# A change to a kernel

A Trainium2 kernel in raw Bass. Each change is traced through the code before it is run; then its result is given, and at the end why.

## The inputs

From the reference program:

~~~python
D_MODEL = 1024
BATCH = 1
SEQ = 256
DEPTH = 2
GRID_W = 64
CTX_LEN = 256
N_MIXERS = 2
N_ATT_LAYERS = (DEPTH + 1) // 2
N_MLSTM_LAYERS = DEPTH // 2
ATT_HEADS = 8
ATT_KV_HEADS = 2
ATT_GROUP = ATT_HEADS // ATT_KV_HEADS
ATT_HEAD_DIM = D_MODEL // ATT_HEADS
ROPE_PAIRS_PER_AXIS = ATT_HEAD_DIM // 4
ROPE_THETA = 10000.0
Q_BLOCK = 128
MLSTM_HEADS = 4
MLSTM_V_DIM = D_MODEL // MLSTM_HEADS
MLSTM_QK_DIM = MLSTM_V_DIM // 2
MLSTM_CONV_W = 3
MLSTM_CHUNK = 64
D_FF = 2816
N_MOD = 9
DEEPNORM_ALPHA = (2.0 * DEPTH) ** 0.25
DEEPNORM_BETA = (8.0 * DEPTH) ** -0.25
LN_EPS = 1e-5
RMS_EPS = 1e-6
DEPTH_2 = 1
N_HEADS = 8
HEAD_DIM = 64
V_DIM = 2 * HEAD_DIM
QK_WIDTH = N_HEADS * 2 * HEAD_DIM
ATTN_WIDTH = N_HEADS * V_DIM
SUBLN_EPS = 1e-5
LRU_WIDTH = D_MODEL
LRU_BLOCKS = 16
LRU_BLOCK_W = LRU_WIDTH // LRU_BLOCKS
CONV_WIDTH = 4
LRU_C = 8.0
N_GROUPS = 4
EXPERTS_PER_GROUP = 8
N_EXPERTS = N_GROUPS * EXPERTS_PER_GROUP
TOP_K_INNER = 2
EXPERT_FF = 512
ROUTER_BIAS_SCALE = 0.01
def setup_inputs(seed=0):
    out = dict(first_inputs(seed))
    for name, value in second_inputs(seed + 1).items():
        if name != "x":
            out[name + "_2"] = value
    return out
def setup_inputs(seed=0):
    import zlib
    import numpy as np
    out = dict(_drawn_inputs(seed))
    spreads = {}
    factors = {'att_q_gain': 8.0,
     'att_k_gain': 8.0,
     'ml_conv_b': 8.0,
     'ml_norm_g': 8.0,
     'lam_q1_2': 8.0,
     'b_rg_2': 26.897,
     'b_ig_2': 5.445,
     'b_rt_group_2': 15.097,
     'b_rt_expert_2': 9.683,
     'g_ple_2': 6.895}
    for name, (base, spread) in spreads.items():
        noise = np.random.default_rng([zlib.crc32(name.encode()), seed]).standard_normal(out[name].shape)
        drawn = base * np.exp(spread * noise) if base else spread * noise
        out[name] = __import__('jax').numpy.asarray(drawn.astype(out[name].dtype))
    for name, factor in factors.items():
        out[name] = (out[name] * factor).astype(out[name].dtype)
    return out
~~~

## The kernel

This version passes the check below. Parts that the changes do not touch are left out, as marked.

~~~python
from contextlib import ExitStack
import numpy as np
import concourse.bass as bass
from concourse import mybir
P = 128
D = 1024
KD = D // P
SEQ = 256
CTX = 256
TOK = SEQ + CTX
FF = 2816
FFB = FF // P
HALF_A, HALF_B = 12, 10
# ... lines 14 to 21 stand in the diff
ALPHA = (2.0 * 2) ** 0.25
LN_EPS, RMS_EPS, SUBLN_EPS = 1e-5, 1e-6, 1e-5
# ... lines 24 to 26 left out
LAM_INIT = 0.8 - 0.6
LRU_C = 8.0
# ... lines 29 to 36 stand in the diff
FIRST = {}
_n = 0
for _name, _count in PLAN:
    FIRST[_name] = (_n, _n + _count)
# ... lines 41 to 48 left out
VEC_AT = {}
_n = 0
for _name, _count in VECTORS:
    VEC_AT[_name] = _n
# ... lines 53 to 71 left out
class Signal:
    def __init__(self, sem):
        self.sem, self.n = sem, 0
# ... lines 75 to 81 stand in the diff
            return ctx.enter_context(nc.sbuf_tensor(name, shape, dt))
        def sig(name):
            return Signal(ctx.enter_context(nc.semaphore(name)))
        raw = sb("raw", [P, RING, TILE])
        whi = sb("whi", [P, RING, TILE], F32R)
        wlo = sb("wlo", [P, RING, TILE], F32R)
# ... lines 88 to 90 left out
        work = sb("work", [P, 12, TOK])
        tmp = sb("tmp", [P, 4, TOK])
        vec = sb("vec", [P, N_VEC - START_VEC])
        const = sb("const", [P, KEPT_CONST])
        mods = sb("mods", [P, 2, 2, N_MOD, KD])
        ones_one = sb("ones_one", [P, SEQ])
        ratio = sb("ratio", [P, SEQ])
# ... lines 98 to 103 stand in the diff
        def ps(i):
            return bank[i // 2][:, i % 2, :]
# ... lines 106 to 113 left out
        ident = cst("ident", 128)
# ... lines 115 to 118 left out
        lo_done = ctx.enter_context(nc.semaphore("lo_done"))
        tile_used = ctx.enter_context(nc.semaphore("tile_used"))
# ... lines 121 to 164 left out
        def split_next(act, n, slot, turn):
            if isinstance(n, int) and n + RING >= TILES:
                act.wait_ge(tile_used, n + 1)
                return
            split_hi(act, n + RING, slot, turn + 1)
        def plain_splits(act, t0, t1):
            each_tile(act, t0, t1, lambda n, slot, turn, _: split_next(act, n, slot, turn))
        def mm3(pe, out, w_hi, w_lo, x_hi, x_lo, start):
            pe.matmul(out, w_hi, x_hi, start=start, stop=False, skip_group_check=True)
            pe.matmul(out, w_hi, x_lo, start=False, stop=False, skip_group_check=True)
            return pe.matmul(out, w_lo, x_hi, start=False, stop=True, skip_group_check=True)
        def c_unit(pe, n, slot, outs, cols=slice(0, TOK), ready=None, start=True, shared=False):
            tile_ready(pe, n, shared)
            for b in range(2):
                for k in range(KD):
                    if ready is not None and b == 0:
                        ready(k)
                    at = slice(k * 256 + b * P, k * 256 + b * P + P)
                    last = mm3(pe, outs[b], whi[:, slot, at], wlo[:, slot, at],
                               xm[:, 0, k, cols], xm[:, 1, k, cols], start and k == 0)
            last.then_inc(tile_used, 1)
        def t_unit(pe, n, slot, outs, blocks, fresh):
            pe.wait_ge(lo_done, n + 1)
            for t in range(blocks):
                at = slice(t * P, t * P + P)
                for k in range(KD):
                    w = slice(k * 256, k * 256 + 256)
                    start = k == 0 and t % 2 == 0 if fresh else k == 0
                    last = mm3(pe, outs[t], xm[:, 0, k, at], xm[:, 1, k, at],
                               whi[:, slot, w], wlo[:, slot, w], start)
            last.then_inc(tile_used, 1)
        def d_unit(pe, n, slot, outs, xs, first, signal=None, shared=False):
            tile_ready(pe, n, shared)
            def one(kk, ko):
                at = slice(kk * D + ko * P, kk * D + ko * P + P)
                x_hi, x_lo = xs(kk)
                width = x_hi.shape[-1]
# ... lines 202 to 213 left out
            last.then_inc(tile_used, 1)
        def d_outs(width):
# ... lines 216 to 221 stand in the diff
        mean_done, cent, squared, var_step, std_done = (sig("mean_done"), sig("cent"), sig("squared"),
                                                        sig("var_step"), sig("std_done"))
        rstd_done, normed = sig("rstd_done"), sig("normed")
        vlink, slink, tlink = sig("vlink"), sig("slink"), sig("tlink")
        def linked(eng, link):
            def run(ins):
                ins.then_inc(link.sem, 1)
                link.n += 1
                eng.wait_ge(link.sem, link.n)
            return run
        class Modulated:
# ... lines 233 to 236 left out
            def act(self, act):
                for k in range(KD):
                    if k >= 2:
                        act.wait_ge(xm_r.sem, self.r + k - 1)
                    for s in range(self.s):
                        at = slice(s * SEQ, s * SEQ + SEQ)
                        nc.scalar.activation(tmp[:, k % 2, at], h[:, k, at], ACT.Identity,
                                             bias=mod(self.layer, self.part, s, k),
                                             scale=mod(self.layer, self.part + 1, s, k)).then_inc(xm_f.sem, 1)
            def dve(self, dve):
                w = slice(0, self.width)
                for k in range(KD):
                    dve.wait_ge(xm_f.sem, self.f + self.s * (k + 1))
                    nc.vector.tensor_copy(xm[:, 0, k, w], tmp[:, k % 2, w]).then_inc(xm_h.sem, 1)
                    dve.wait_ge(xm_h.sem, self.h + k + 1)
                    nc.vector.tensor_tensor(xm[:, 1, k, w], tmp[:, k % 2, w], xm[:, 0, k, w].bitcast(F32),
                                            ALU.subtract).then_inc(xm_r.sem, 1)
# ... lines 254 to 353 left out
        def stage(t0, t1, tensor, vector, scalar):
            with nc.Block(no_gpsimd_drain=True) as block:
                @block.sync
                def _(sp):
                    load_tiles(sp, min(t0 + 2 * RING, TILES), min(t1 + 2 * RING, TILES))
                @block.gpsimd
                def _(pool):
                    split_lo(pool, min(t0 + RING, TILES), min(t1 + RING, TILES))
                @block.scalar
                def _(act):
                    scalar(act)
                @block.vector
                def _(dve):
                    vector(dve)
                @block.tensor
                def _(pe):
                    tensor(pe)
        params_in, silu_c_done, ada_used, row_done = sig("params_in"), sig("silu_c_done"), sig("ada_used"), sig("row_done")
        rows_out, rows_in, turned, masks_done = sig("rows_out"), sig("rows_in"), sig("turned"), sig("masks_done")
        start_vec = tmp[:, 3, 0:START_VEC]
        rows = work[:, :, :].rearrange("p a b -> p (a b)").rearrange("p (g n) -> p g n", g=2)
        with nc.Block(no_gpsimd_drain=True) as block:
            @block.sync
            def _(sp):
                for slot in range(RING):
                    sp.dma_start(raw[:, slot, :], stream[slot]).then_inc(landed[slot], 16)
                with sp.Fori(1, ADA_TILES // RING) as i:
                    for slot in range(RING):
                        sp.wait_ge(ada_used.sem, (i - 1) * RING + slot + 1)
                        sp.dma_start(raw[:, slot, :], stream[i * RING + slot]).then_inc(landed[slot], 16)
                for slot in range(RING):
                    sp.wait_ge(ada_used.sem, ADA_TILES - RING + slot + 1)
                    sp.dma_start(raw[:, slot, :], stream[ADA_TILES + slot]).then_inc(landed[slot], 16)
                for slot in range(RING):
                    sp.wait_ge(lo_done, slot + 1)
                    sp.dma_start(raw[:, slot, :], stream[ADA_TILES + RING + slot]).then_inc(landed[slot], 16)
# ... lines 390 to 394 left out
            def _(act):
                act.dma_start(start_vec, vec_d[:, 0:START_VEC]).then_inc(params_in.sem, 16)
                act.wait_ge(params_in.sem, 16)
                nc.scalar.activation(silu_c[:, :, :].rearrange("p k s -> p (k s)"), start_vec[:, 0:16], ACT.Silu)\
                    .then_inc(silu_c_done.sem, 1)
                act.dma_start(vec[:, :], vec_d[:, START_VEC:N_VEC]).then_inc(params_in.sem, 16)
                act.dma_start(const[:, :], const_d[:, 0:KEPT_CONST]).then_inc(params_in.sem, 16)
                act.dma_start(h[:, :, :], x_d).then_inc(params_in.sem, 16)
                for g in range(ADA_TILES // ADA_GROUP):
# ... lines 404 to 411 stand in the diff
                    nc.scalar.copy(whi[:, n, :], raw[:, n, :]).then_inc(hi_done, 1)
            @block.vector
            def _(dve):
# ... lines 415 to 439 stand in the diff
                def ada(g, slot):
# ... lines 441 to 450 left out
                with pe.Fori(1, ADA_TILES // RING) as i:
                    for slot in range(RING):
                        turn16 = i * 16 + 16
# ... lines 454 to 462 stand in the diff
            mx = Modulated(layer, part, width)
            w = slice(0, width)
            parts = []
# ... lines 466 to 474 left out
            def tensor(pe):
                for i, (g0, g1, d1, ag, hf, hh, hr, rs) in enumerate(parts):
# ... lines 477 to 481 left out
                    if i == 1:
                        pe.wait_ge(res.sem, parts[0][-1].r + KD * parts[0][-1].s)
# ... lines 484 to 488 left out
                    for d in range(g1, d1):
                        pe.wait_ge(hid_r.sem, hr + (g1 - g0))
# ... lines 491 to 507 left out
            def vector(dve):
                mx.dve(dve)
                dve.wait_ge(xm_a.sem, mx.a + KD)
                for i, (g0, g1, d1, ag, hf, hh, hr, rs) in enumerate(parts):
                    if i == 1:
                        dve.wait_ge(tile_used, parts[0][2])
                    def up(n, slot, turn, u, ag=ag, hf=hf, hh=hh, hr=hr):
# ... lines 515 to 518 left out
                        at = slice(u, u + 1) if isinstance(u, int) else bass.ds(u, 1)
# ... lines 520 to 522 left out
                        nc.vector.tensor_tensor(hid[:, 1, at, w], work[:, 3 + slot:4 + slot, w],
                                                hid[:, 0, at, w].bitcast(F32), ALU.subtract).then_inc(hid_r.sem, 1)
                    each_tile(dve, g0, g1, up)
                    if i == 1:
                        dve.wait_ge(res.sem, parts[0][-1].r + KD * parts[0][-1].s)
# ... lines 528 to 535 left out
        v_of = [hid[:, a, 10:12, :].rearrange("p a b -> p (a b)").rearrange("p (t c) -> p t c", t=4) for a in range(2)]
        rope = work[:, 10:12, :].rearrange("p a b -> p (a b)")[:, 0:2 * SEQ + 128]
        sq_done, rms_done, head_f, swapped, rope_in = (sig("sq_done"), sig("rms_done"), sig("head_f"), sig("swapped"),
                                                       sig("rope_in"))
        head_std, head_r = sig("head_std"), sig("head_r")
        def attention_in():
            t0, t1 = FIRST["att_in"]
# ... lines 543 to 559 stand in the diff
                        if j >= 1:
                            pe.wait_ge(head_std.sem, b_std + j)
# ... lines 562 to 567 stand in the diff
                        pe.wait_ge(rope_in.sem, 16)
# ... lines 569 to 574 left out
            def scalar(act):
# ... lines 576 to 587 stand in the diff
                        nc.scalar.activation(work[:, 2:4, :], pair(2)[:, :, :], ACT.Sqrt, bias=eps[:, 1:2], scale=1.0 / P)\
                            .then_inc(head_std.sem, 1)
            def vector(dve):
# ... lines 591 to 593 left out
                for u in range(5):
                    gain = v("q_gain") if u < 4 else v("k_gain")
                    dst = [q_of[a][:, 2 * u:2 * u + 2, :] if u < 4 else k_of[a] for a in range(2)]
# ... lines 597 to 609 left out
                    for b in range(2):
                        run(nc.vector.tensor_tensor(work[:, 4 + b, 0:SEQ], work[:, 7, b * 256:b * 256 + 256],
                                                    work[:, 6, b * 256:b * 256 + 256], ALU.add))
# ... lines 613 to 619 stand in the diff
            stage(t0, t1, tensor, vector, scalar)
        row_max, exp_done, prob_done, prob_t, prob_s, pv_done, o_done = (
            sig("row_max"), sig("exp_done"), sig("prob_done"), sig("prob_t"), sig("prob_s"), sig("pv_done"), sig("o_done"))
        score_done = sig("score_done")
        def attention_core():
            items = [(hd, s) for hd in range(8) for s in range(2)]
            n_items = len(items)
# ... lines 627 to 633 stand in the diff
                hd, s = items[i]
# ... lines 635 to 638 left out
                for q in range(2):
                    at = slice(s * SEQ + q * P, s * SEQ + q * P + P)
# ... lines 641 to 643 left out
            def tensor(pe):
                scores(pe, 0)
# ... lines 646 to 651 stand in the diff
                        if i >= 1:
                            pe.wait_ge(prob_s.sem, b_ps + i)
                        for b in range(k0, k1):
                            for q in range(2):
                                at = (b - k0) * 256 + q * P
# ... lines 657 to 673 stand in the diff
                return [xm[:, a, 6:8, :].rearrange("p a b -> p (a b)") for a in range(2)]
            def scalar(act):
                for i, (hd, s) in enumerate(items):
# ... lines 677 to 680 left out
                    for q in range(2):
                        nc.scalar.activation(work[:, 2 * (i % 2) + q, kk], ps(2 * (i % 2) + q)[:, kk], ACT.Exp,
# ... lines 683 to 688 stand in the diff
                    s = items[i][1]
# ... lines 690 to 696 left out
                for i, (hd, s) in enumerate(items):
# ... lines 698 to 706 left out
                        .then_inc(prob_done.sem, 1)
# ... lines 708 to 735 stand in the diff
                           d == t0, d_block if d == t1 - 1 else None)
                ln.pe(pe)
            def scalar(act):
                plain_splits(act, t0, t1)
# ... lines 740 to 749 stand in the diff
        flat_hid = [hid[:, a, :, :].rearrange("p a b -> p (a b)") for a in range(2)]
        mk = [flat_hid[a][:, 0:4 * TOK].rearrange("p (h t) -> p h t", h=4) for a in range(2)]
        mv = [flat_hid[a][:, 4 * TOK:12 * TOK].rearrange("p (t c) -> p t c", t=4) for a in range(2)]
        q_raw = work[:, 0:2, :].rearrange("p a b -> p (a b)").rearrange("p (h t) -> p h t", h=4)
        o_gate = work[:, 2:6, :].rearrange("p a b -> p (a b)").rearrange("p (k t) -> p k t", k=KD)
# ... lines 755 to 758 left out
        def mlstm_in():
# ... lines 760 to 805 left out
            def vector(dve):
# ... lines 807 to 830 left out
                for j in range(4):
# ... lines 832 to 853 left out
                    if j < 2:
                        dve.wait_ge(conv_act.sem, j + 1)
                        dst = [mk[a][:, 2 * j:2 * j + 2, :] for a in range(2)]
                        run(nc.vector.tensor_copy(dst[0], work[:, 8:10, :]))
                        run(nc.vector.tensor_tensor(dst[1], work[:, 8:10, :], dst[0].bitcast(F32), ALU.subtract))
                for j in range(4):
                    u = 5 + j
                    dve.wait_ge(tile_used, t0 + u + 1)
                    vv = pair(u % 4)[:, :, :].rearrange("p a (t c) -> p (a t) c", c=256)
                    dst = [mv[a][:, :, j * 256:j * 256 + 256] for a in range(2)]
                    run(nc.vector.tensor_copy(dst[0], vv))
                    nc.vector.tensor_tensor(dst[1], vv, dst[0].bitcast(F32), ALU.subtract).then_inc(ml_evac.sem, 1)
            stage(t0, t1, tensor, vector, scalar)
        cols_turned, spread, ml_args, ml_exp, ml_prob, ml_turned, ml_split, ml_num, ml_var, ml_std, ml_hn, ml_hnt, ml_out = (
            sig(n) for n in ("cols_turned", "spread", "ml_args", "ml_exp", "ml_prob", "ml_turned", "ml_split", "ml_num",
# ... lines 869 to 878 stand in the diff
            gcol = tmp[:, 3, 0:256]
            def row(hd, back):
                return hd + 32 * back
            def tensor(pe):
# ... lines 883 to 887 left out
                def front(i):
                    hd, t = items[i]
# ... lines 890 to 898 left out
                    at = slice(t * P, t * P + P)
                    mm3(pe, ps(i % 2), mq[0][:, hd, at], mq[1][:, hd, at], mk[0][:, hd, :], mk[1][:, hd, :], True)\
                        .then_inc(score_done.sem, 1)
                def middle(i):
                    pe.wait_ge(ml_prob.sem, i + 1)
                    if i >= 1:
                        pe.wait_ge(ml_split.sem, i)
# ... lines 906 to 919 stand in the diff
                    pe.wait_ge(ml_hn.sem, i + 1)
                    if i >= 1:
                        pe.wait_ge(ml_out.sem, i)
                    for b in range(2):
                        last = pe.transpose(ps(7)[:, b * P:b * P + P], tmp[:, 0, b * P:b * P + P], ident)
                    last.then_inc(ml_hnt.sem, 1)
                front(0)
# ... lines 927 to 932 stand in the diff
                back_end(n_items - 1)
            def scalar(act):
                act.dma_start(tmp[0:GATE_ROWS, 1:3, :].rearrange("p a b -> p (a b)"),
                              const_d[0:GATE_ROWS, CONST_AT["select"]:CONST_AT["slots"]]).then_inc(select_in.sem, 16)
                act.wait_ge(cols_ready.sem, 1)
                for i in range(n_items + 1):
                    if i < n_items:
                        hd, t = items[i]
# ... lines 941 to 945 left out
                    if i >= 1:
# ... lines 947 to 952 stand in the diff
                run(nc.vector.tensor_tensor(mq[1], q_raw, mq[0].bitcast(F32), ALU.subtract))
# ... lines 954 to 957 left out
                def args(i):
                    hd, t = items[i]
                    dve.wait_ge(spread.sem, hd + 1)
# ... lines 961 to 967 left out
                def probs(i):
                    hd, t = items[i]
# ... lines 970 to 983 left out
                    nc.vector.scalar_tensor_tensor(out=work[:, 8, :], in0=work[:, 8, :], scalar=small[:, 4:5],
                                                   in1=work[:, 9, :], op0=ALU.mult, op1=ALU.add).then_inc(ml_prob.sem, 1)
                def split(i):
                    dve.wait_ge(ml_turned.sem, i + 1)
                    if i >= 1:
                        dve.wait_ge(ml_num.sem, i)
# ... lines 990 to 996 stand in the diff
                    dve.wait_ge(ml_std.sem, i + 1)
# ... lines 998 to 1000 left out
                    nc.vector.tensor_scalar(tmp[:, 0, 0:256], num, small[:, 18:19], small[:, 21:22], ALU.subtract, ALU.mult)\
                        .then_inc(ml_hn.sem, 1)
                def gated(i):
                    hd, t = items[i]
# ... lines 1005 to 1012 left out
                    last.then_inc(ml_out.sem, 1)
                args(0)
                for i in range(n_items):
                    probs(i)
                    if i + 1 < n_items:
                        args(i + 1)
                    split(i)
                    if i >= 1:
# ... lines 1021 to 1027 stand in the diff
        r8 = work[:, 4:8, :].rearrange("p a b -> p (a b)").rearrange("p (k t) -> p k t", k=KD)
        i8 = work[:, 8:12, :].rearrange("p a b -> p (a b)").rearrange("p (k t) -> p k t", k=KD)
        t8 = tmp[:, :, :].rearrange("p a b -> p (a b)").rearrange("p (k t) -> p k t", k=KD)
# ... lines 1031 to 1037 left out
        def lru_in():
            t0, t1 = FIRST["lru_in"]
            rms = RmsNorm("g_mix")
            def tensor(pe):
# ... lines 1042 to 1050 left out
                pe.wait_ge(lo_done, n + 1)
                for kb in range(KD):
# ... lines 1053 to 1055 left out
                    for g in range(2):
                        at = slice((2 * kb + g) * P, (2 * kb + g) * P + P)
# ... lines 1058 to 1271 left out
                def output(i):
                    dve.wait_ge(s["df_std"], i + 1)
                    run(nc.vector.reciprocal(ratio[:, :], sq_buf[:, :]))
                    nc.vector.scalar_tensor_tensor(out=h[:, i, spare], in0=ps(5)[:, 0:256], scalar=sub_gain,
                                                   in1=ratio[:, :], op0=ALU.mult, op1=ALU.mult).then_inc(s["df_out"], 1)
# ... lines 1277 to 1351 left out
        before = work[:, 11, 0:P]
# ... lines 1353 to 1765 left out
        def ple():
# ... lines 1767 to 1779 left out
            def scalar(act):
# ... lines 1781 to 1783 left out
                for u in range(4):
                    n = t0 + 1 + u
                    split_next(act, n, n % RING, (n + ADA_TILES) // RING)
                    act.wait_ge(tile_used, n + 1)
                    nc.scalar.activation(g8[:, 2 * u:2 * u + 2, :],
                                         ps(u).rearrange("p (a b) -> p a b", a=2), ACT.Sigmoid).then_inc(ple_gate.sem, 1)
            def vector(dve):
# ... lines 1791 to 1796 left out
                for k in range(KD):
# ... lines 1798 to 1800 left out
                    nc.vector.tensor_tensor(h[:, k, lat], h[:, k, lat], g8[:, k, :], ALU.add).then_inc(res.sem, 1)
            stage(t0, t1, tensor, vector, scalar)
        def last_norm():
            rms = RmsNorm("g_final")
            def scalar(act):
                rms.act(act)
                act.wait_ge(out_ready.sem, 1)
                act.dma_start(out_d, work[:, 0:KD, lat]).then_inc(out_sent.sem, 16)
# ... lines 1809 to 1812 left out
            stage(TILES, TILES, rms.pe, vector, scalar)
# ... lines 1814 to 1825 stand in the diff
        diff_attention()
# ... lines 1827 to 1835 left out
def pack_stream(a):
    out = np.zeros((ADA_TILES + TILES, P, TILE), np.float32)
    n = 0
    def add(tile):
# ... lines 1840 to 1842 left out
    def columns(w, first=0, count=None):
        for c in range(first, first + (count or w.shape[1] // 256)):
            add(column_tile(w, slice(c * 256, c * 256 + 256)))
# ... lines 1846 to 1848 left out
    def gate_up(w_gate, w_up, j):
        at = slice(j * P, j * P + P)
        add(column_tile(np.concatenate([w_gate[:, at], w_up[:, at]], axis=1), slice(0, 256)))
    def ffn(w_in, w_out):
        for first, count in ((0, HALF_A), (HALF_A, HALF_B)):
            for j in range(first, first + count):
# ... lines 1855 to 1864 stand in the diff
    w = a["ml_w_in"][0]
    gates = np.zeros((D, 256), np.float32)
    gates[:, 0:4], gates[:, 32:36] = w[:, 3072:3076], w[:, 3080:3084]
    gates[:, 128:132], gates[:, 160:164] = w[:, 3076:3080], w[:, 3084:3088]
    columns(gates)
    columns(w, 2, 2)
# ... lines 1871 to 1876 stand in the diff
    columns(w, 12, 4)
    columns(w, 16, 4)
    block = np.zeros((P, KD, 2, P), np.float32)
    for g, name in enumerate(("w_rg_2", "w_ig_2")):
        for b in range(16):
            at = slice(b % 2 * 64, b % 2 * 64 + 64)
# ... lines 1883 to 1917 left out
    parts = {
        "c": np.stack([a["c"][0], a["c_ctx"]], 1).reshape(KD, P, 2).transpose(1, 0, 2).reshape(P, 16),
        "ada_b": blocks(a["ada_b"]), "ln_g": blocks(a["ln_g"]), "ln_b": blocks(a["ln_b"]),
        "q_gain": blocks(a["att_q_gain"]), "k_gain": blocks(a["att_k_gain"]),
        "ml_conv_w": blocks(a["ml_conv_w"]), "ml_conv_b": blocks(a["ml_conv_b"]), "ml_norm_g": blocks(a["ml_norm_g"]),
        "gate_b": gates(a["ml_gate_b"][0]),
# ... lines 1924 to 1930 left out
def pack_constants():
# ... lines 1932 to 1937 left out
    for hd in range(4):
        select[hd, hd], select[32 + hd, 4 + hd] = 1.0, 1.0
    parts = {
# ... lines 1941 to 1946 left out
def kernel(**inputs):
# ... lines 1948 to 1950 left out
    arrays = {
# ... lines 1952 to 1954 left out
        "x_t": np.ascontiguousarray(np.concatenate([a["x"][0], a["ctx"][0]]).T.reshape(KD, P, TOK).transpose(1, 0, 2)),
        "p_t": np.ascontiguousarray(a["p_2"][0, 0].T.reshape(2, P, SEQ).transpose(1, 0, 2)),
# ... lines 1957 to 1965 stand in the diff
~~~

## The check

Each version is built for the chip and then run in the instruction-level simulator with its race detector on. The run must end, and the outputs must be finite and agree with the reference within bounds. A version can fail by a data race, a semaphore race, a deadlock, NaN or inf, wrong values, a read of memory that it has not written, or a refusal by the build. The simulator fills memory that was never written with NaN and refuses most reads of bytes that still belong to an earlier tile. The race detector takes semaphore waits and drains, with what follows from them, as order. Queue order serves between TensorE's matmuls and transposes, except in the row-tile case below; on another engine it does not order a compute instruction's write after an earlier compute instruction's read, whatever the distance. It also counts as data races, when nothing orders them, two engines on one PSUM bank and 32-partition quadrant, reads included; two matmuls from different row tiles of one tiling mode into one bank and quadrant; and two Pool instructions in which different Q7 cores both read or both write the same 16 partitions, the cores being counted from each operand's start partition. A wait on an engine's compute instruction covers its earlier compute instructions. Most reads of SBUF or PSUM bytes last written under another tensor's name are refused, padding included.

## Change 1, to the kernel above

~~~diff
--- before.py
+++ after.py
@@ -14,8 +14,9 @@
 TILE = 2048
 RING = 3
 N_MOD = 9
-ADA_TILES = 2 * N_MOD * D // 256
 ADA_GROUP = 12
+ADA_TILES = 2 * ADA_GROUP
+LATE_GROUPS = 4
 EXPERTS, GROUPS, PER_GROUP, EFF = 32, 4, 8, 512
 FEW = 128
 FFN_TILES = FFB + FFB // 2
@@ -29,8 +30,8 @@
 MASKED = -1e30
 GELU_C = (2.0 / np.pi) ** 0.5
 PLAN = [
-    ("ffn00", FFN_TILES), ("att_in", 6), ("att_out", 4), ("ffn01", FFN_TILES),
-    ("ffn10", FFN_TILES), ("ml_in", 13), ("ml_out", 4), ("ffn11", FFN_TILES),
+    ("ffn00", FFN_TILES), ("att_in", 6 + ADA_GROUP), ("att_core", 2 * ADA_GROUP), ("att_out", 4), ("ffn01", FFN_TILES),
+    ("ffn10", FFN_TILES), ("ml_in", 13), ("ml_core", ADA_GROUP), ("ml_out", 4), ("ffn11", FFN_TILES),
     ("lru_in", 9), ("qkv", 12), ("gates_ab", 8), ("lru_br", 4), ("attn_br", 4), ("w_out", 4),
     ("router", 1), ("experts", EXPERTS * 6), ("ple", 5),
 ]
@@ -75,7 +76,7 @@
     def take(self, k):
         self.n += k
         return self.n - k
-def program(nc, stream, vec_d, const_d, x_d, p_d, ada_d, out_d):
+def program(nc, stream, vec_d, const_d, x_d, p_d, ada_d, late_d, out_d):
     ctx = ExitStack()
     with ctx:
         def sb(name, shape, dt=F32):
@@ -98,6 +99,7 @@
         sq_buf = sb("sq_buf", [P, SEQ])
         eps = sb("eps", [P, 3])
         silu_c = sb("silu_c", [P, KD, 2])
+        split_c = sb("split_c", [P, KD, 4], F32R)
         small = sb("small", [P, 64])
         idx8 = sb("idx8", [P, 2, 2, 8], U32)
         bank = [ctx.enter_context(nc.psum_tensor(f"bank{i}", [P, 2, 512], F32)) for i in range(4)]
@@ -216,6 +218,61 @@
             if width == TOK:
                 return [ps(ko) for ko in range(KD)]
             return [ps(4 + ko // 2)[:, ko % 2 * SEQ:ko % 2 * SEQ + SEQ] for ko in range(KD)]
+        late_copied, late_stored, late_in, late_sum, late_added = (
+            sig(n) for n in ("late_copied", "late_stored", "late_in", "late_sum", "late_added"))
+        def late_unit(pe, n, i, out):
+            if i >= 1:
+                pe.wait_ge(late_copied.sem, i)
+            pe.wait_ge(lo_done, n + 1)
+            for k in range(KD):
+                at = slice(k * 256, k * 256 + 256)
+                for w in (whi, wlo):
+                    last = pe.matmul(out[0:4, 0:256], split_c[:, k, :], w[:, n % RING, at],
+                                     start=(k == 0 and w is whi), stop=(k == KD - 1 and w is wlo))
+            last.then_inc(tile_used, 1)
+        def late_rows(act, n, i, out, buffers):
+            act.wait_ge(tile_used, n + 1)
+            if i >= 2:
+                act.wait_ge(late_stored.sem, 16 * (i - 1))
+            b = slice(i % 2 * 256, i % 2 * 256 + 256)
+            nc.scalar.copy(buffers[0:4, b], out[0:4, 0:256]).then_inc(late_copied.sem, 1)
+            split_next(act, n, n % RING, (n + ADA_TILES) // RING)
+            act.wait_ge(late_copied.sem, i + 1)
+            j = i % ADA_GROUP
+            act.dma_start(late_d[i // ADA_GROUP, :, j * 256:j * 256 + 256], buffers[0:4, b]).then_inc(late_stored.sem, 16)
+        def late_back(act, g0, g1, dst):
+            act.wait_ge(late_stored.sem, 16 * ADA_GROUP * g1)
+            act.dma_start(dst.rearrange("p (g c) -> p g c", c=P),
+                          late_d[g0:g1].rearrange("g r (l p) -> (r l) g p", p=P)).then_inc(late_in.sem, 16)
+        def late_turn(pe, groups, src):
+            pe.wait_ge(late_in.sem, late_in.take(16) + 16)
+            for g in range(groups):
+                for half in range(2):
+                    last = pe.matmul(ps(7)[:, g * 48:g * 48 + 48], src[:, g * P:g * P + P],
+                                     ident[0:96, half * 48:half * 48 + 48], start=(half == 0), stop=(half == 1),
+                                     skip_group_check=True)
+            last.then_inc(late_sum.sem, 1)
+        def adjust(run, layer, parts):
+            for s in range(2):
+                for part in parts:
+                    m = mods[:, s, layer, part]
+                    if part % 3 == 1:
+                        run(nc.vector.tensor_scalar(m, m, 1.0, None, ALU.add))
+                    if part in (2, 8):
+                        run(nc.vector.tensor_scalar(m, m, 0.5, None, ALU.mult))
+        def late_add(dve, run, g0, g1):
+            n = late_sum.take(1)
+            dve.wait_ge(late_sum.sem, n + 1)
+            sums = ps(7)[:, 0:48 * (g1 - g0)].rearrange("p (g s l) -> p g s l", s=2, l=24)
+            for s in range(2):
+                m = mods[:, s].rearrange("p l m k -> p (l m k)")[:, 48 + 24 * g0:48 + 24 * g1]\
+                    .rearrange("p (g l) -> p g l", l=24)
+                last = nc.vector.tensor_tensor(m, m, sums[:, :, s, :], ALU.add)
+                if s == 0:
+                    run(last)
+            last.then_inc(late_added.sem, 1)
+            dve.wait_ge(late_added.sem, n + 1)
+            return n + 1
         xm_f, xm_h, xm_r, xm_a = sig("xm_f"), sig("xm_h"), sig("xm_r"), sig("xm_a")
         act_gate, hid_f, hid_h, hid_r = sig("act_gate"), sig("hid_f"), sig("hid_h"), sig("hid_r")
         d_block, res = sig("d_block"), sig("res")
@@ -404,8 +461,8 @@
                     act.wait_ge(row_done.sem, ADA_GROUP * (g + 1))
                     act.dma_start(ada_d[:, g * 3072:(g + 1) * 3072], rows[0:2, g % 2, :]).then_inc(rows_out.sem, 16)
                     act.wait_ge(rows_out.sem, 16 * (g + 1))
-                act.dma_start(tmp[0:96, 0, 0:384].rearrange("r (q p) -> r q p", q=3),
-                              ada_d.rearrange("s (l p) -> (s l) p", p=P).rearrange("(q r) p -> r q p", r=96))\
+                act.dma_start(tmp[0:96, 0, 0:P],
+                              ada_d.rearrange("s (l p) -> (s l) p", p=P))\
                     .then_inc(rows_in.sem, 16)
                 for n in range(RING):
                     act.wait_ge(landed[n], 16 * (ADA_TILES // RING) + 16)
@@ -415,25 +472,25 @@
                 nc.vector.memset(eps[:, 0:1], LN_EPS)
                 nc.vector.memset(eps[:, 1:2], RMS_EPS)
                 nc.vector.memset(eps[:, 2:3], 1.0)
+                run = linked(dve, vlink)
+                dve.wait_ge(silu_c_done.sem, 1)
+                run(nc.vector.tensor_copy(split_c[:, :, 0:2], silu_c[:, :, :]))
+                run(nc.vector.tensor_tensor(split_c[:, :, 2:4], silu_c[:, :, :], split_c[:, :, 0:2].bitcast(F32),
+                                            ALU.subtract))
+                for s in range(2):
+                    run(nc.vector.tensor_copy(mods[:, s].rearrange("p l m k -> p (l m k)"),
+                                              start_vec[:, VEC_AT["ada_b"]:VEC_AT["ada_b"] + 144]))
                 for g in range(ADA_TILES // ADA_GROUP):
-                    if g >= 2:
-                        dve.wait_ge(rows_out.sem, 16 * (g - 1))
                     with dve.Fori(0, ADA_GROUP // RING) as i:
                         for slot in range(RING):
                             dve.wait_ge(ada_used.sem, i * RING + (g * ADA_GROUP + slot + 1))
                             nc.vector.tensor_copy(rows[0:2, g % 2, bass.ds(i * (RING * 256) + slot * 256, 256)],
                                                   ps(slot)[0:2, 0:256]).then_inc(row_done.sem, 1)
                 dve.wait_ge(turned.sem, 1)
-                run = linked(dve, vlink)
-                ada_b = start_vec[:, VEC_AT["ada_b"]:VEC_AT["ada_b"] + 144]
                 for s in range(2):
-                    m = mods[:, s].rearrange("p l m k -> p (l m k)")
-                    run(nc.vector.tensor_tensor(m, ps(3)[:, s * 144:s * 144 + 144], ada_b, ALU.add))
-                    for layer in range(2):
-                        for part in (1, 4, 7):
-                            run(nc.vector.tensor_scalar(mods[:, s, layer, part], mods[:, s, layer, part], 1.0, None, ALU.add))
-                        for part in (2, 8):
-                            run(nc.vector.tensor_scalar(mods[:, s, layer, part], mods[:, s, layer, part], 0.5, None, ALU.mult))
+                    m = mods[:, s, 0].rearrange("p m k -> p (m k)")[:, 0:48]
+                    run(nc.vector.tensor_tensor(m, m, ps(3)[:, s * 48:s * 48 + 48], ALU.add))
+                adjust(run, 0, range(6))
             @block.tensor
             def _(pe):
                 pe.wait_ge(silu_c_done.sem, 1)
@@ -454,9 +511,7 @@
                         ada(i * RING + slot, slot)
                 pe.wait_ge(rows_in.sem, 16)
                 pe.wait_ge(params_in.sem, 64)
-                for q in range(3):
-                    last = pe.transpose(ps(3)[:, q * 96:q * 96 + 96], tmp[0:96, 0, q * P:q * P + P], ident[0:96, 0:96])
-                last.then_inc(turned.sem, 1)
+                pe.transpose(ps(3)[:, 0:96], tmp[0:96, 0, 0:P], ident[0:96, 0:96]).then_inc(turned.sem, 1)
         def ffn(name, layer, which, width):
             t0, _ = FIRST[name]
             part = 6 * which
@@ -543,17 +598,22 @@
             mx = Modulated(0, 3, TOK)
             b_sq, b_rms, b_f, b_sw, b_r = sq_done.take(5), rms_done.take(5), head_f.take(5), swapped.take(5), head_r.take(6)
             b_std = head_std.take(5)
+            late_bank, buffers = ps(7), work[:, 11, :]
+            def late(unit, u, b, *more):
+                if u < 6:
+                    unit(t0 + 3 * u + 1 + b, 2 * u + b, late_bank, *more)
             def tensor(pe):
                 for u in range(8):
                     if u < 5:
                         if u >= 2:
                             pe.wait_ge(head_f.sem, b_f + u - 1)
-                        c_unit(pe, t0 + u, (t0 + u) % RING, [ps(2 * (u % 2)), ps(2 * (u % 2) + 1)],
+                        c_unit(pe, t0 + 3 * u, t0 % RING, [ps(2 * (u % 2)), ps(2 * (u % 2) + 1)],
                                ready=mx.ready(pe) if u == 0 else None)
                     if u == 5:
                         pe.wait_ge(head_f.sem, b_f + 4)
-                        t_unit(pe, t0 + 5, (t0 + 5) % RING,
+                        t_unit(pe, t0 + 15, t0 % RING,
                                [ps(2 + t // 2)[:, t % 2 * 256:t % 2 * 256 + 256] for t in range(4)], 4, False)
+                    late(lambda *at: late_unit(pe, *at), u, 0)
                     if 1 <= u <= 5:
                         j = u - 1
                         pe.wait_ge(sq_done.sem, b_sq + j + 1)
@@ -562,6 +622,7 @@
                         for b in range(2):
                             last = pe.matmul(ps(4 + b), ones_one[:, 0:P], work[:, b, :], start=True, stop=True)
                         last.then_inc(rms_done.sem, 1)
+                    late(lambda *at: late_unit(pe, *at), u, 1)
                     if 2 <= u <= 6:
                         j = u - 2
                         pe.wait_ge(head_f.sem, b_f + j + 1)
@@ -576,12 +637,15 @@
                 act.dma_start(rope, const_d[:, KEPT_CONST:KEPT_CONST + 2 * SEQ + 128]).then_inc(rope_in.sem, 16)
                 mx.act(act)
                 for u in range(6):
-                    split_next(act, t0 + u, (t0 + u) % RING, (t0 + u + ADA_TILES) // RING)
+                    split_next(act, t0 + 3 * u, t0 % RING, (t0 + 3 * u + ADA_TILES) // RING)
                     if u < 5:
-                        act.wait_ge(tile_used, t0 + u + 1)
+                        act.wait_ge(tile_used, t0 + 3 * u + 1)
                         if u >= 1:
                             act.wait_ge(rms_done.sem, b_rms + u)
                         nc.scalar.activation(work[:, 0:2, :], pair(u % 2)[:, :, :], ACT.Square).then_inc(sq_done.sem, 1)
+                    for b in range(2):
+                        late(lambda *at: late_rows(act, *at), u, b, buffers)
+                    if u < 5:
                         act.wait_ge(rms_done.sem, b_rms + u + 1)
                         if u >= 1:
                             act.wait_ge(head_f.sem, b_f + u)
@@ -613,7 +677,7 @@
                     run(nc.vector.tensor_copy(dst[0], work[:, 4:6, :]))
                     nc.vector.tensor_tensor(dst[1], work[:, 4:6, :], dst[0].bitcast(F32), ALU.subtract)\
                         .then_inc(head_r.sem, 1)
-                dve.wait_ge(tile_used, t1)
+                dve.wait_ge(tile_used, t0 + 16)
                 vv = pair(1)[:, :, :].rearrange("p a (t c) -> p (a t) c", c=256)
                 run(nc.vector.tensor_copy(v_of[0], vv))
                 nc.vector.tensor_tensor(v_of[1], vv, v_of[0].bitcast(F32), ALU.subtract).then_inc(head_r.sem, 1)
@@ -627,7 +691,12 @@
             b_sc, b_mx, b_ex, b_pr, b_pt, b_ps, b_pv, b_o = (
                 score_done.take(n_items), row_max.take(n_items), exp_done.take(2 * n_items), prob_done.take(n_items),
                 prob_t.take(n_items), prob_s.take(n_items), pv_done.take(n_items), o_done.take(n_items))
-            t0 = FIRST["att_in"][1]
+            t0, t1 = FIRST["att_core"]
+            late_bank, buffers = ps(7), tmp[:, 0, :]
+            def late(unit, i, b, *more):
+                if i < n_items and not (b == 1 and i % 2):
+                    j = i + (i + 1) // 2 + b
+                    unit(t0 + j, ADA_GROUP + j, late_bank, *more)
             def keys(s):
                 return (0, 4) if s == 0 else (2, 4)
             def scores(pe, i):
@@ -646,6 +715,7 @@
                 for i in range(n_items + 1):
                     if i + 1 < n_items:
                         scores(pe, i + 1)
+                    late(lambda *at: late_unit(pe, *at), i, 0)
                     if i < n_items:
                         k0, k1 = keys(items[i][1])
                         pe.wait_ge(prob_done.sem, b_pr + i + 1)
@@ -657,17 +727,18 @@
                                 last = pe.transpose(ps(4 + at // 512)[:, at % 512:at % 512 + P],
                                                     work[:, 2 * (i % 2) + q, b * P:b * P + P], ident)
                         last.then_inc(prob_t.sem, 1)
+                    late(lambda *at: late_unit(pe, *at), i, 1)
                     if i >= 1:
                         j = i - 1
                         hd, s = items[j]
                         k0, k1 = keys(s)
                         pe.wait_ge(prob_s.sem, b_ps + j + 1)
-                        if j >= 2:
-                            pe.wait_ge(o_done.sem, b_o + j - 1)
+                        if j >= 1:
+                            pe.wait_ge(o_done.sem, b_o + j)
                         c0 = hd // 4 * P
                         for b in range(k0, k1):
                             pt = slice((b - k0) * 256, (b - k0) * 256 + 256)
-                            last = mm3(pe, ps(6 + j % 2)[:, 0:256], v_of[0][:, b, c0:c0 + P], v_of[1][:, b, c0:c0 + P],
+                            last = mm3(pe, ps(6)[:, 0:256], v_of[0][:, b, c0:c0 + P], v_of[1][:, b, c0:c0 + P],
                                        pt_of(j)[0][:, pt], pt_of(j)[1][:, pt], b == k0)
                         last.then_inc(pv_done.sem, 1)
             def pt_of(j):
@@ -683,6 +754,9 @@
                                              bias=small[:, 4 + 2 * (i % 2) + q:5 + 2 * (i % 2) + q], scale=ATT_SCALE,
                                              accum_out=small[:, 8 + 2 * (i % 2) + q:9 + 2 * (i % 2) + q])\
                             .then_inc(exp_done.sem, 1)
+                    for b in range(2):
+                        late(lambda *at: late_rows(act, *at), i, b, buffers)
+                late_back(act, 0, 3, tmp[0:96, 1, 0:384])
             def vector(dve):
                 run = linked(dve, vlink)
                 def maxima(i):
@@ -708,28 +782,30 @@
                     dve.wait_ge(prob_t.sem, b_pt + i + 1)
                     if i >= 1:
                         dve.wait_ge(pv_done.sem, b_pv + i)
+                        output(dve, i - 1, run)
                     n = (k1 - k0) * 256
                     src = pair(2)[:, :, :].rearrange("p a b -> p (a b)")[:, 0:n]
                     run(nc.vector.tensor_copy(pt_of(i)[0][:, 0:n], src))
                     nc.vector.tensor_tensor(pt_of(i)[1][:, 0:n], src, pt_of(i)[0][:, 0:n].bitcast(F32), ALU.subtract)\
                         .then_inc(prob_s.sem, 1)
-                    if i >= 1:
-                        output(dve, i - 1, run)
                 output(dve, n_items - 1, run)
             def output(dve, j, run):
                 hd, s = items[j]
                 dve.wait_ge(pv_done.sem, b_pv + j + 1)
-                nc.vector.tensor_copy(work[:, 4 + hd, s * SEQ:s * SEQ + SEQ], ps(6 + j % 2)[:, 0:256])\
+                nc.vector.tensor_copy(work[:, 4 + hd, s * SEQ:s * SEQ + SEQ], ps(6)[:, 0:256])\
                     .then_inc(o_done.sem, 1)
-            stage(t0, t0, tensor, vector, scalar)
-        def project(name, layer, part, width, index, source):
+            stage(t0, t1, tensor, vector, scalar)
+        def project(name, layer, part, width, index, source, late, late_src):
             t0, t1 = FIRST[name]
+            late_parts = [((g + 2) // 3, range((g + 2) % 3 * 3, (g + 2) % 3 * 3 + 3)) for g in range(*late)]
             rs = Residual(t1, layer, part, width)
             ln = LayerNorm(index, width, rs)
             b_r = xm_r.take(KD)
             w = slice(0, width)
             outs = d_outs(width)
             def tensor(pe):
+                late_turn(pe, late[1] - late[0], late_src)
+                pe.wait_ge(late_added.sem, late_sum.n)
                 for d in range(t0, t1):
                     pe.wait_ge(xm_r.sem, b_r + 2 * (d - t0) + 2)
                     d_unit(pe, d, d % RING, outs, lambda kk, j=d - t0: (xm[:, 0, 2 * j + kk, w], xm[:, 1, 2 * j + kk, w]),
@@ -740,10 +816,13 @@
                 ln.act(act)
             def vector(dve):
                 run = linked(dve, vlink)
+                late_add(dve, run, *late)
                 for k in range(KD):
                     run(nc.vector.tensor_copy(xm[:, 0, k, w], source(k)))
                     nc.vector.tensor_tensor(xm[:, 1, k, w], source(k), xm[:, 0, k, w].bitcast(F32), ALU.subtract)\
                         .then_inc(xm_r.sem, 1)
+                for layer, parts in late_parts:
+                    adjust(run, layer, parts)
                 rs.dve(dve)
                 ln.dve(dve)
             stage(t0, t1, tensor, vector, scalar)
@@ -869,10 +948,15 @@
                              "ml_var", "ml_std", "ml_hn", "ml_hnt", "ml_out"))
         cols_ready, select_in = sig("cols_ready"), sig("select_in")
         def mlstm_core():
-            t0 = FIRST["ml_in"][1]
+            t0, t1 = FIRST["ml_core"]
             items = [(hd, t) for hd in range(4) for t in range(2)]
             n_items = len(items)
             b_sc = score_done.take(n_items)
+            late_bank, buffers = ps(6), work[:, 0, :]
+            def late(unit, i, b, *more):
+                if i < n_items and not (b == 1 and i % 2):
+                    j = i + (i + 1) // 2 + b
+                    unit(t0 + j, 3 * ADA_GROUP + j, late_bank, *more)
             rows = slice(0, GATE_ROWS)
             mpt = [xm[:, a, 2, :] for a in range(2)]
             select = tmp[0:GATE_ROWS, 1:3, :].rearrange("p a b -> p (a b)").rearrange("p (r c) -> p r c", r=8)
@@ -906,14 +990,15 @@
                     for b in range(4):
                         last = pe.transpose(ps(4)[:, b * P:b * P + P], work[:, 8, b * P:b * P + P], ident)
                     last.then_inc(ml_turned.sem, 1)
+                    late(lambda *at: late_unit(pe, *at), i, 1)
+                    if i >= 1:
+                        pe.wait_ge(ml_hn.sem, i)
                     pe.wait_ge(ml_split.sem, i + 1)
-                    if i >= 2:
-                        pe.wait_ge(ml_hn.sem, i - 1)
                     hd = items[i][0]
                     for b in range(4):
                         pt = slice(b * P, b * P + P)
                         vc = slice(hd * 256, hd * 256 + 256)
-                        last = mm3(pe, ps(5 + i % 2)[:, 0:256], mpt[0][:, pt], mpt[1][:, pt],
+                        last = mm3(pe, ps(5)[:, 0:256], mpt[0][:, pt], mpt[1][:, pt],
                                    mv[0][:, b, vc], mv[1][:, b, vc], b == 0)
                     last.then_inc(ml_num.sem, 1)
                 def back_end(i):
@@ -927,6 +1012,7 @@
                 for i in range(n_items):
                     if i + 1 < n_items:
                         front(i + 1)
+                    late(lambda *at: late_unit(pe, *at), i, 0)
                     middle(i)
                     if i >= 1:
                         back_end(i - 1)
@@ -947,6 +1033,9 @@
                         act.wait_ge(ml_var.sem, i)
                         nc.scalar.activation(small[:, 20:21], small[:, 19:20], ACT.Sqrt, bias=eps[:, 0:1])\
                             .then_inc(ml_std.sem, 1)
+                    for b in range(2):
+                        late(lambda *at: late_rows(act, *at), i, b, buffers)
+                late_back(act, 3, 4, work[0:96, 1, 0:P])
             def vector(dve):
                 run = linked(dve, vlink)
                 run(nc.vector.tensor_copy(mq[0], q_raw))
@@ -990,7 +1079,7 @@
                     run(nc.vector.tensor_copy(mpt[0], ps(4)))
                     nc.vector.tensor_tensor(mpt[1], ps(4), mpt[0].bitcast(F32), ALU.subtract).then_inc(ml_split.sem, 1)
                 def norm(i):
-                    num = ps(5 + i % 2)[:, 0:256]
+                    num = ps(5)[:, 0:256]
                     dve.wait_ge(ml_num.sem, i + 1)
                     run(nc.vector.bn_stats(small[:, 8:14], num))
                     nc.vector.bn_aggr(small[:, 18:20], small[:, 8:14]).then_inc(ml_var.sem, 1)
@@ -1021,7 +1110,7 @@
                         gated(i - 1)
                     norm(i)
                 gated(n_items - 1)
-            stage(t0, t0, tensor, vector, scalar)
+            stage(t0, t1, tensor, vector, scalar)
         lat = slice(0, SEQ)
         spare = slice(SEQ, TOK)
         g8 = work[:, 0:4, :].rearrange("p a b -> p (a b)").rearrange("p (k t) -> p k t", k=KD)
@@ -1814,12 +1903,12 @@
         ffn("ffn00", 0, 0, TOK)
         attention_in()
         attention_core()
-        project("att_out", 0, 5, TOK, 1, lambda k: work[:, 4 + k, :])
+        project("att_out", 0, 5, TOK, 1, lambda k: work[:, 4 + k, :], (0, 3), tmp[0:96, 1, 0:384])
         ffn("ffn01", 0, 1, TOK)
         ffn("ffn10", 1, 0, TOK)
         mlstm_in()
         mlstm_core()
-        project("ml_out", 1, 5, SEQ, 4, lambda k: o_gate[:, k, :])
+        project("ml_out", 1, 5, SEQ, 4, lambda k: o_gate[:, k, :], (3, 4), work[0:96, 1, 0:P])
         ffn("ffn11", 1, 1, SEQ)
         lru_in()
         qkv()
@@ -1855,10 +1944,12 @@
                 gate_up(w_in[:, :FF], w_in[:, FF:], j)
             for r in range(first // 2, (first + count) // 2):
                 add(row_tile(w_out, r))
-    for layer in range(2):
-        columns(a["ada_w"][layer])
+    columns(a["ada_w"][0], 0, ADA_TILES)
     ffn(a["ffn_w_in"][0, 0], a["ffn_w_out"][0, 0])
-    columns(a["att_w_in"][0])
+    for u in range(6):
+        columns(a["att_w_in"][0], u, 1)
+        columns(a["ada_w"][0], ADA_TILES + 2 * u, 2)
+    columns(a["ada_w"][1], 0, 2 * ADA_GROUP)
     rows(a["att_w_out"][0])
     ffn(a["ffn_w_in"][0, 1], a["ffn_w_out"][0, 1])
     ffn(a["ffn_w_in"][1, 0], a["ffn_w_out"][1, 0])
@@ -1871,6 +1962,7 @@
     columns(w, 0, 2)
     columns(w, 4, 4)
     columns(w, 8, 4)
+    columns(a["ada_w"][1], 2 * ADA_GROUP, ADA_GROUP)
     rows(a["ml_w_out"][0])
     ffn(a["ffn_w_in"][1, 1], a["ffn_w_out"][1, 1])
     w = a["w_in_2"][0]
@@ -1957,9 +2049,10 @@
     }
     nc = bacc.Bacc("TRN2", target_bir_lowering=False, num_devices=1)
     args = [nc.dram_tensor(name, x.shape, F32, kind="ExternalInput").ap() for name, x in arrays.items()]
-    ada_rows = nc.dram_tensor("ada_rows", (2, 2 * N_MOD * D), F32, kind="Internal").ap()
+    ada_rows = nc.dram_tensor("ada_rows", (2, ADA_TILES * 256), F32, kind="Internal").ap()
+    late_rows = nc.dram_tensor("late_rows", (LATE_GROUPS, 4, ADA_GROUP * 256), F32, kind="Internal").ap()
     out = nc.dram_tensor("out", (P, KD, SEQ), F32, kind="ExternalOutput").ap()
-    program(nc, *args, ada_rows, out)
+    program(nc, *args, ada_rows, late_rows, out)
     r = run_bass_kernel_spmd(nc, [arrays], core_ids=[0])
     y = r.results[0]["out"]
     return np.ascontiguousarray(y.transpose(1, 0, 2).reshape(D, SEQ).T).reshape(1, SEQ, D)
~~~

### Trace

1. Hunks in order.
 - Constants: ADA_TILES 72 to 24, LATE_GROUPS = 4. PLAN: att_in 18 tiles, att_core 24, ml_core 12.
 - New `split_c` [P, KD, 4] F32R, 128 bytes per partition.
 - New helpers `late_unit`, `late_rows`, `late_back`, `late_turn`, `adjust`, `late_add`, and five `late_*` semaphores.
 - Prologue: one 96-row transpose into ps(3), `split_c` and the ada bias written by VectorE, two row groups.
 - attention_in: late tiles on ps(7), buffer `work[:, 11, :]`.
 - attention_core: late on ps(7), buffer `tmp[:, 0, :]`, PV only on ps(6), output moved earlier.
 - project: late turn and add on ps(7).
 - mlstm_core: late on ps(6), numerator only on ps(5), buffer `work[:, 0, :]`.
 - Packing and DRAM tensors follow.

2. Do the tile counts agree? 33 FFN tiles precede att_in, so t0 = 33 and slot `t0 % RING` = 0. Unit u uses tiles 33+3u, 34+3u, 35+3u in slots 0, 1, 2. The pack loop adds one att_w_in tile and two ada tiles per u, and u = 5 ends at tile 50, the last of 18. In att_core `j = i + (i + 1) // 2 + b` gives 0, 1 for i=0, 2 for i=1, 3, 4 for i=2, and 23 for i=15: 24 tiles. The same formula over 8 items ends at 11: 12 tiles. The counts match the packing.

3. Prologue. `split_c` reads `silu_c` after `silu_c_done`. The bias copies read `start_vec`, whose DMA ACT awaited before that same signal. The two row groups use `g % 2` = 0 and 1 once each, so removing the `rows_out` wait loses no reuse order. `ada_d` becomes 2 × 48 rows of 128, which is the 96-row load. Columns s*48 to s*48+48 of ps(3) go to parts 0 to 5 of layer 0. The mapping is consistent.

4. Arithmetic of the late rows. Rows 0-1 of `split_c` are the high half and rows 2-3 the low half; both meet whi and wlo. `late_back` lays (r l) = 4×24 = 96 partitions. `late_turn` adds rows 0-47 and 48-95 through two halves of `ident`. mods offset 48 + 24*g0 starts at part 6 of layer 0. `late_parts` gives (0, 6-8), (1, 0-2), (1, 3-5), (1, 6-8). This is right.

5. Can attention_in deadlock? Middle trip u=2: PE runs the c_unit, then late 4, which needs `late_copied` 4, supplied by ACT's trip 1. It then runs the rms matmul for j=1, which needs `sq_done` 2 from ACT trip 1. ACT's Square for u=2 needs `rms_done` 2, just given; ACT then copies late 4, and PE's late 5 needs `late_copied` 5. ACT's later `rms_done` 3 needs PE trip 3, whose late 6 needs `late_copied` 6, already given by the late 5 copy. No cycle appears in the printed lines.

6. Is the attention_in buffer free? It is `late_bank, buffers = ps(7), work[:, 11, :]`. `late_rows` writes `buffers[0:4, b]` with b = 0:256 for even i and 256:512 for odd i. The rope table is `work[:, 10:12, :]` flattened and cut to `0:2 * SEQ + 128`, which is 640 columns. With TOK = 512 that is all of `work[:, 10]` plus `work[:, 11, 0:128]`. So even late rows land on partitions 0-3, columns 0-127 of row 11, inside the rope table.

7. Is that overlap ordered? ACT issues `act.dma_start(rope, ...)` with `rope_in` +16 at the start of the stage, then mx.act, then trip u=0: split, `tile_used` 34, Square, and `late_rows` for i=0. That call waits on `tile_used` 35, and for i=0 there is no `late_stored` wait; then `nc.scalar.copy(buffers[0:4, 0:256], ...)`. No ACT line printed on this path waits on `rope_in`. PE's wait on it is under `2 <= u <= 6`, after the late 0 tile whose `tile_used` the copy awaits, so nothing passes back from it. A VectorE wait in left-out lines could carry order only through something PE or ACT waits on first. The Square at u=0 and PE's first c_unit depend on xm, and the first late unit on `split_c` and its weight tile, not on the rope in any printed line. The DMA was issued by the same queue, but issue is not completion: the Trainium skill's DMA page states that the completion semaphore is the only ordering an author has. The DMA write and the ACT write of `work[0:4, 11, 0:128]` are unordered. This is a data race.

8. Does the race matter beyond the detector? If the DMA lands first, the copy overwrites 4 rows of the table's last 128 columns before PE's rope step at u=2, and i=2, 4, ... keep overwriting them. If it lands second, late row 0 may be spoiled before it is stored. Values would be wrong too, but the unordered pair is met first.

9. Another place: `late_stored`. At i=2, `act.wait_ge(late_stored.sem, 16)` stands with DMAs 0 and 1 both in flight on one semaphore. Sixteen can be met by a mix of the two; the Trainium skill's DMA page describes exactly this filling. That is a possible semaphore fault, at u=1, later than step 7.

10. Is `late_added` waited for correctly in project? `stage` traces vector before tensor, so `late_sum.n` is already 1 (then 2) when PE's wait is built. It closes there.

11. PV on ps(6) alone: PE waits `o_done` j before item j, and `output(i - 1)` now precedes the VectorE split of i, whose `prob_s` lets PV i start. No cycle. ml numerator: PE waits `ml_hn` i before writing ps(5) again, and ml_hn follows both statistics and the normalizing read. The swap bank in attention_in stands in left-out lines, so its relation to ps(7) is not judged.

12. Weighing: step 7 is in printed lines, needs no rare schedule and comes at the first late copy. Step 9 follows later, and the wrong values of step 8 would show only at the end. The forecast is a data race on `work[:, 11, 0:128]` between the rope load (and PE's use of it) and the ACT row copy.

Verdict before the run: it fails with a data race (chance of passing: 4 in 100).

### Result

The version failed with a data race.

~~~text
RaceCondition: Single-core race (core 0)
WRITE(work) without proper synchronization with prior op WRITE(work) that updates rope_in to 16, but this WRITE only waited on rope_in >= 0. The prior op is SDMA packets on HWDGE queue of Activation (qActDynamicHW) engines 0,1,2,3,4,5,6,7,8,9,10,11,12,13,14,15 (#7 on engine 0).
Prior Instruction I-2424 : ACT DMACopy out=[dt.float32@work_set+5120:[[6144, 128], [1, 640]]] in=[dt.float32@constants_set+392:[[2568, 128], [1, 640]]] queue=qActDynamicHW mode=Copy oob_is_err=True cce_op=AluOpType.bypass single_packet=False ant_dge_precooked=True  update:S[rope_in]+=16
Current Instruction I-2453 : ACT TensorCopy wait:S[tile_used]>=35 out=[dt.float32@work_set+5632:[[6144, 4], [1, 256]]] in=[dt.float32@bank3_set+512:[[1024, 4], [1, 256]]]  update:S[late_copied]++1
~~~

## Trying a fix

Steps 6 and 7: the prior DMACopy is the 640-column rope load, I-2453 the first late copy, 256 columns from byte 5632. The buffer must leave the table; columns 128 to 383 of row 11 hold one slot. Step 9's partial wait must count every issued store.

~~~diff
--- before.py
+++ after.py
@@ -233,7 +233,7 @@
         def late_rows(act, n, i, out, buffers):
             act.wait_ge(tile_used, n + 1)
-            if i >= 2:
-                act.wait_ge(late_stored.sem, 16 * (i - 1))
-            b = slice(i % 2 * 256, i % 2 * 256 + 256)
+            if i >= 1:
+                act.wait_ge(late_stored.sem, 16 * i)
+            b = slice(0, 256)
             nc.scalar.copy(buffers[0:4, b], out[0:4, 0:256]).then_inc(late_copied.sem, 1)
             split_next(act, n, n % RING, (n + ADA_TILES) // RING)
@@ -599,5 +599,5 @@
             b_sq, b_rms, b_f, b_sw, b_r = sq_done.take(5), rms_done.take(5), head_f.take(5), swapped.take(5), head_r.take(6)
             b_std = head_std.take(5)
-            late_bank, buffers = ps(7), work[:, 11, :]
+            late_bank, buffers = ps(7), work[:, 11, 128:384]
             def late(unit, u, b, *more):
                 if u < 6:
~~~

The copy now starts where the 640 table columns end. Waiting for `16 * i` leaves no store in flight when the slot is rewritten or the next store is issued, so both the reuse and the count are ordered. The added waits depend only on issued DMAs and close no cycle. The risk is a second fault in left-out lines: the swap bank against ps(7), or uses of `tmp` and `work` in the two core stages. Chance of passing: 77 in 100.

The patched version passed the check.

The run confirms that the patched version passes the check; it was not run on a chip. The try's "byte 5632" is wrong: the message's offsets count elements, 11 * 512. The patch cures the overlap and the partial wait, neither hunk tested alone. That nothing else in attention_in holds columns 128 to 383 of row 11 rests on left-out lines and on the passing run. It gives up the second slot in all three stages; in the two core stages both halves could stay, with the wait for `16 * i` just before `act.dma_start`.

## Why change 1 failed

The deciding rule is on the Trainium skill's DMA page: only the full completion increment tells that the data has landed; issue from the same queue does not.

A chip can be harmed either way: the copy lands in the table before PE's rope step (`pe.wait_ge(rope_in.sem, 16)`, from u=2), or the load lands on late row 0 before it is stored. What the rope step reads of the overlapped columns stands in left-out lines, so the harm to it is inferred. In the kernel before the change, no late copy existed to write there.

The trace in hindsight. The forecast of the trace was right, and steps 6 and 7 decided it. Step 7 left open a VectorE wait in left-out lines; the message settles that none ordered this pair.

Step 9 names a second fault in the failing version, which no run reported because the race came first. The second store's increments are ordered neither after the wait for 16 nor after the first store's, so they can fill that count. In the patched version each store is issued only after a wait that counts all earlier ones.

The passing run agrees with steps 2, 4, 5, 10 and 11, whose lines the patched version keeps; step 5 rested partly on left-out lines.

To carry over. When a change picks a row of a shared work buffer as staging space, flatten every other view of that buffer in the same stage into column ranges. Then check that each overlapping access is ordered against the new write. For an earlier DMA load its full completion count, awaited directly or through a chain of waits, gives that order; that the same engine issued the load does not. That wait alone does not free the bytes: the last read of the loaded data must also come before the write.
